# A change to a kernel

A Trainium2 kernel in Tile for eight cores. Each change is traced through the code before it is run; then its result is given, and at the end why.

## The inputs

From the reference program:

~~~python
D_MODEL = 1024
BATCH = 1
SEQ = 1024
DEPTH = 1
EPS = 1e-6
SSM_WIDTH = 512
SSM_GROUP = 16
SSM_GROUPS = SSM_WIDTH // SSM_GROUP
SSM_STATE = 64
DT_MIN = 1e-3
DT_MAX = 1e-1
NSA_HEADS = 8
NSA_KV_HEADS = 2
GQA_RATIO = NSA_HEADS // NSA_KV_HEADS
HEAD_DIM = 64
NSA_WIDTH = NSA_HEADS * HEAD_DIM
KV_WIDTH = NSA_KV_HEADS * HEAD_DIM
CMP_LEN = 32
CMP_STRIDE = 16
CMP_HIDDEN = 256
SLC_LEN = 64
N_SEL = 16
N_LOCAL = 2
WINDOW = 512
Q_BLOCK = 128
BIG = 1e4
REL_BUCKETS = 32
REL_MAX_DIST = 128
D_FF = -(-8 * D_MODEL // (3 * 256)) * 256
IN_SIZES = [SSM_WIDTH, NSA_WIDTH] + [KV_WIDTH] * 6 + [3 * NSA_HEADS, 2 * D_MODEL]
IN_COLS = sum(IN_SIZES)
IN_SPLITS = [int(v) for v in np.cumsum(IN_SIZES)[:-1]]
kernel_name = "hybrid_s5_nsa_gated_block"
~~~

The reference program's inputs, by name, type and shape, before any split over the cores:

~~~text
x: bfloat16 [1, 1024, 1024]
norm_mix_g: bfloat16 [1, 1024]
w_in: bfloat16 [1, 1024, 3864]
ssm_a_re: bfloat16 [1, 32, 64]
ssm_a_im: bfloat16 [1, 32, 64]
ssm_log_dt: bfloat16 [1, 32]
ssm_b_re: bfloat16 [1, 32, 64, 16]
ssm_b_im: bfloat16 [1, 32, 64, 16]
ssm_c_re: bfloat16 [1, 32, 16, 64]
ssm_c_im: bfloat16 [1, 32, 16, 64]
ssm_d: bfloat16 [1, 512]
ssm_w_glu: bfloat16 [1, 512, 512]
w_up_ssm: bfloat16 [1, 512, 1024]
cmp_pos_k: bfloat16 [1, 32, 64]
cmp_pos_v: bfloat16 [1, 32, 64]
cmp_w1_k: bfloat16 [1, 2048, 256]
cmp_w2_k: bfloat16 [1, 256, 64]
cmp_w1_v: bfloat16 [1, 2048, 256]
cmp_w2_v: bfloat16 [1, 256, 64]
rel_bias: bfloat16 [32, 8]
w_up_nsa: bfloat16 [1, 512, 1024]
w_out: bfloat16 [1, 1024, 1024]
norm_ffn_g: bfloat16 [1, 1024]
w_ffn_gate: bfloat16 [1, 1024, 2816]
w_ffn_up: bfloat16 [1, 1024, 2816]
w_ffn_down: bfloat16 [1, 2816, 1024]
norm_final_g: bfloat16 [1024]
~~~

## The kernel

This version passes the check below. Parts that the changes do not touch are left out, as marked.

~~~python
import math
import numpy as np
import ml_dtypes
import concourse.bass as bass
from concourse import mybir, replica_groups
from concourse.replica_groups import PhysicalAddress
BF = mybir.dt.bfloat16
F32 = mybir.dt.float32
AF = mybir.ActivationFunctionType
OP = mybir.AluOpType
AX = mybir.AxisListType
NEG = -1e30
TWO_PI = 2.0 * math.pi
MAGIC = 12582912.0
EPS = 1e-6
GROUPS = [list(range(8))]
SBUF_BYTES = 207 * 1024
S5_BYTES = 52 * 1024
def input_shard_spec():
    a = ("core_a", "core_b", "hbm")
    return {
        "x": (None, a, None),
# ... lines 23 to 37 left out
def _bucket(d):
    n = np.maximum(d, 0)
    nf = np.maximum(n, 1).astype(np.float32)
    large = 16 + (np.log(nf / np.float32(16)) / np.float32(math.log(128 / 16)) * np.float32(16)).astype(np.int32)
    large = np.minimum(large, 31)
    return np.where(n < 16, n, large)
def _onehot(d):
    oh = np.zeros((33, d.size), np.float32)
    b = _bucket(d)
    ok = d >= 0
    oh[b[ok], np.nonzero(ok)[0]] += 1.0
    oh[31, ok] -= 1.0
    oh[32, ~ok] = 1.0
    return oh
def _bf(a):
    return np.ascontiguousarray(a).astype(ml_dtypes.bfloat16)
def kernel(tc, ins, outs):
    nc = tc.nc
    V, S, P, T, D = nc.vector, nc.scalar, nc.gpsimd, nc.tensor, nc.sync
# ... lines 57 to 83 left out
    with (
        tc.sbuf_pool(name="all", bufs=1) as kp,
        tc.tile_pool(name="dram", bufs=1, space=bass.MemoryType.DRAM) as dp,
        tc.psum_pool(name="psb", bufs=2) as pb,
        tc.psum_pool(name="pss", bufs=4) as pss,
    ):
        def big(nm):
            return pb.tile([128, 1024], F32, name=nm, tag="big")
        def sm(nm, dt=F32):
            return pss.tile([128, 512 if dt == F32 else 1024], dt, name=nm, tag="sm")
        plan = {"phase": 0.0, "s5": 0.0}
        arenas = {"main": (0, SBUF_BYTES - S5_BYTES, []), "s5": (SBUF_BYTES - S5_BYTES, SBUF_BYTES, [])}
        def room(shape, dt, arena="main"):
            lo_, hi_, tiles = arenas[arena]
            n = int(np.prod(shape[1:])) * (4 if dt == F32 else 2)
            n = (n + 31) // 32 * 32
            at = lo_
            for lo, hi in sorted((o, o + s_) for o, s_, e_ in tiles if e_ >= plan["s5" if arena == "s5" else "phase"]) + [(hi_, hi_)]:
                if lo - at >= n:
                    return at, n
                at = max(at, hi)
            return None, n
        def sb(shape, dt, nm, end=9, arena="main"):
            off, n = room(shape, dt, arena)
            assert off is not None, (nm, n, plan["phase"])
            arenas[arena][2].append((off, n, end))
            return kp.tile(shape, dt, name=nm, offset=off, tag="at_" + nm, bufs=1)
        def phase(p):
            plan["phase"] = p
# ... lines 113 to 120 left out
        with tc.collective(replica_groups=GROUPS, shared_outs=[t_[:] for t_ in (kk, vv, qq, uq, hg, z, oall)], sems=7) as cc:
            sems = list(cc.sems)
            def exchange(dst, src, **pattern):
                sem = sems.pop(0)
                inc = cc.remote_dma_broadcast_einops(dst, src, remote_sem=sem, **pattern)
                cc.wait_inc(sem, inc, acquire=[dst])
            def a2a(dst, src, pattern):
                exchange(dst, src, rearrange=pattern)
# ... lines 129 to 131 left out
            def bulk(out, in_, depth=2, after=None):
                d_ = D.dma_start(out=out, in_=in_)
                if after is not None:
                    tc.add_manual_dep(d_.ins, after.ins.name, mybir.DependencyInfo(mybir.DependencyClass.Sync, mybir.DependencyReason.DATA), reason="bulk start")
                if len(chain) >= depth:
                    tc.add_manual_dep(d_.ins, chain[-depth].ins.name, mybir.DependencyInfo(mybir.DependencyClass.Sync, mybir.DependencyReason.DATA), reason="bulk chain")
                chain.append(d_)
# ... lines 139 to 154 left out
            CC = sb([64, 256], BF, "CC", 3.9)
# ... lines 156 to 212 left out
            def rstd_of(src, nm, junk):
                ss = sb([128, 1], F32, "ss_" + nm)
                S.activation(junk, src, AF.Square, accum_out=ss[:])
                ms = sb([128, 1], F32, "ms_" + nm)
                V.tensor_scalar(ms[:], ss[:], 1.0 / 1024, EPS, OP.mult, OP.add)
                r = sb([128, 1], F32, "r_" + nm)
                P.tensor_tensor(r[:], ms[:], mhalf[:], OP.pow)
                return r
# ... lines 221 to 233 left out
            d_gs = nc.inline_tensor(np.concatenate([np.tile(np.array([[1.0, 0.0]], np.float32), (4 * 128, 1)),
                                                    np.tile(np.array([[0.0, 1.0]], np.float32), (4 * 128, 1))]), name="c_gsel")
# ... lines 236 to 241 left out
            def load_gu(c):
                w_ = 384 if c < 3 else 256
                t_ = sb([128, 2, 8, w_], BF, "wgu%d" % c, 9, arena="s5")
                wgu.append(t_)
                for e, v_ in enumerate((wgr, wur)):
                    bulk(t_[:, e], v_[:, :, 384 * c:384 * c + w_])
            def load_d(c):
                n = 4 if c < 2 else 3
                t_ = sb([128, n, 1024], BF, "wd%d" % c, 9, arena="s5" if c == 0 else "main")
                wdt.append(t_)
                for e in range(0, n, 2):
                    f = min(e + 2, n)
                    bulk(t_[:, e:f], wdr[:, 4 * c + e:4 * c + f])
            def sf(shape, nm, dt=F32):
                return sb(shape, dt, nm, 4, arena="s5")
            s5v = {}
            def s5_setup():
                are, aim = lam[:, 0:4], lam[:, 4:8]
                sh3 = [128, 4, 16]
                def rnd(dst, src, E=V):
                    k_ = sf(list(dst.shape), "rk%d" % rnd.n)
                    rnd.n += 1
                    E.tensor_scalar(k_[:], src, MAGIC, None, OP.add)
                    E.tensor_scalar(k_[:], k_[:], MAGIC, None, OP.subtract)
                    E.tensor_tensor(dst, src, k_[:], OP.subtract)
# ... lines 267 to 311 left out
                R_ = sf(sh3, "R_", BF)
                I_ = sf(sh3, "I_", BF)
# ... lines 314 to 323 left out
                def cplx(nm, i0, n, a_, b_2, op, E):
                    o = sf([128, 4, n, 16], nm, BF)
                    sh = [128, 4, n, 16]
                    u1, u2 = (c_[:, 0:64 * n].rearrange("p (g n c) -> p g n c", g=4, n=n) for c_ in cpl[E])
                    E.tensor_tensor(u1, R_[:, :, i0:i0 + n].unsqueeze(3).to_broadcast(sh), a_[:].unsqueeze(2).to_broadcast(sh), OP.mult)
                    E.tensor_tensor(u2, I_[:, :, i0:i0 + n].unsqueeze(3).to_broadcast(sh), b_2[:].unsqueeze(2).to_broadcast(sh), OP.mult)
                    E.tensor_tensor(o[:], u1, u2, op)
                    return o
# ... lines 332 to 364 left out
                CB = cplx("CB", 8, 8, Cb, Ca, OP.subtract, P)
                yield
                PB = cplx("PB", 7, 8, bs, bx, OP.add, V)
                PBx = cplx("PBx", 7, 8, bx, bs, OP.subtract, P)
                CA = cplx("CA", 0, 16, Ca, Cb, OP.add, P)
# ... lines 370 to 380 left out
                PT = sf([128, 8, 128], "PT", BF)
# ... lines 382 to 393 left out
                MT = sf([128, 4, 128], "MT", BF)
# ... lines 395 to 397 left out
            def s5_run():
                uqf = uq[:].rearrange("p r t -> p (r t)")
                uqs = uqf.rearrange("p (j s) -> p s j", s=8)
                psU = sm("ps_U")
                for g in range(4):
                    for b in range(8):
                        T.matmul(psU[:, 128 * g:128 * g + 128], wselt[:, g, 112 - 16 * b:240 - 16 * b], uqs[:, 7 - b],
                                 start=(b == 0), stop=(b == 7))
                U = sf([128, 4, 128], "U", BF)
                S.copy(U[:].rearrange("p g j -> p (g j)"), psU[:])
                yield
                PT, rho, CA, CB, cosT, sinT = (s5v[n] for n in ("PT", "rho", "CA", "CB", "cosT", "sinT"))
                psX0 = sm("ps_X0")
                psX1 = sm("ps_X1")
                for g in range(4):
                    T.matmul(psX0[:, 128 * g:128 * g + 128], PT[:, g], U[:, g], start=True, stop=True)
                for g in range(4):
                    T.matmul(psX1[:, 128 * g:128 * g + 128], PT[:, 4 + g], U[:, g], start=True, stop=True)
                W1 = sf([128, 512], "W1")
                W2 = sf([128, 512], "W2")
                V.tensor_tensor(W1[:], cosT, psX0[:], OP.mult)
                V.tensor_tensor(W2[:], sinT, psX1[:], OP.mult)
                yield
                V.tensor_tensor(W1[:], W1[:], W2[:], OP.subtract)
                G = sf([128, 512], "G")
                V.tensor_tensor_scan(G[:], rho[:].rearrange("p g j -> p (g j)"), W1[:], 0.0, OP.mult, OP.add)
                Gv = G[:].rearrange("p (g j) -> p g j", g=4)
                P.tensor_tensor(Gc[:, :, 1:129], Gv, cosT.rearrange("p (g j) -> p g j", g=4), OP.mult)
                P.tensor_tensor(Gs[:, :, 1:129], Gv, sinT.rearrange("p (g j) -> p g j", g=4), OP.mult)
                yield
                psY = sm("ps_Y")
                for g in range(4):
                    o = psY[:, 128 * g:128 * g + 128]
                    T.matmul(o, U[:, g], s5v["MT"][:, g], start=True, stop=False)
                    T.matmul(o, Gc[:, g, 0:128], CA[:, g, 8:16].rearrange("p n c -> p (n c)"), start=False, stop=False)
                    T.matmul(o, Gs[:, g, 0:128], CB[:, g].rearrange("p n c -> p (n c)"), start=False, stop=True)
                y32 = W2
                S.copy(y32[:], psY[:])
                yield
                y2 = W1
                P.tensor_tensor(y2[:], y32[:], y32[:], OP.mult)
                P.tensor_scalar(y2[:], y2[:], 0.044715, 1.0, OP.mult, OP.add)
                P.tensor_tensor(y2[:], y2[:], y32[:], OP.mult)
                yield
                S.activation(y2[:], y2[:], AF.Tanh, scale=math.sqrt(2.0 / math.pi))
                V.tensor_scalar(y32[:], y32[:], 0.5, None, OP.mult)
                yield
                zsend = sb([128, 8, 64], BF, "zsend", 4, arena="s5")
                for g in range(4):
                    V.scalar_tensor_tensor(zsend[:, :, 16 * g:16 * g + 16], y2[:, 128 * g:128 * g + 128].rearrange("p (t c) -> p t c", t=8), 1.0,
                                           y32[:, 128 * g:128 * g + 128].rearrange("p (t c) -> p t c", t=8), OP.add, OP.mult)
                a2a(z[:], zsend[:], "R (S j) t f -> S (j t) R f")
                plan["s5"] = 4.5
                for c in range(4):
                    load_gu(c)
                load_d(0)
            setup = s5_setup()
            def step(n, gen=setup):
                for _ in range(n):
                    next(gen, None)
# ... lines 458 to 513 left out
            drow = dp.tile([1, 752], BF, name="drow")
# ... lines 515 to 520 left out
            def q_mm(ks):
                for k in ks:
                    for hl in range(2):
                        T.matmul(pq[:], (hhi, hlo)[hl][:, k], wq[:, k], start=(hl == 0 and k == 0), stop=(hl == 1 and k == 7))
# ... lines 525 to 574 left out
            a2a(uq[:], usend[:], "R p S f -> S p R f")
            step(1)
            wbr = []
            for t in range(4):
                t_ = sb([128, 8, 512], BF, "wbr%d" % t, 4)
                for h in range(2):
                    bulk(t_[:, 4 * h:4 * h + 4], wr[:, 4 * h:4 * h + 4, 1816 + 512 * t:1816 + 512 * t + 512], after=u_last if t == 0 else None)
                wbr.append(t_)
            psp_ = sm("ps_pos", BF)
            T.transpose(psp_[:, 0:32], post[:], ident[0:32, 0:32])
            posT = sb([128, 32], BF, "posT", 2)
            V.tensor_copy(posT[:], psp_[:, 0:32])
            phase(1)
            r05 = sb([128, 1], F32, "r05")
            V.tensor_scalar(r05[:], r1[:], 0.5, None, OP.mult)
            gT = sb([128, 4, 512], BF, "gT", 5)
            gat = sb([128, 8, 3], F32, "gat", 4)
            S.activation(gat[:, :, 2:3], vv[:, :, 128:129], AF.Tanh, scale=0.5)
            S.activation(gat[:, :, 0:2], vv[:, :, 129:131], AF.Tanh, scale=0.5)
            V.tensor_scalar(gat[:], gat[:], 0.5, 0.5, OP.mult, OP.add)
            osend = sb([128, 8, 64], BF, "osend", 4)
            sums = sb([128, 8, 3], F32, "sums", 4)
            mx = sb([128, 8, 3], F32, "mx", 4)
            obuf = sb([128, 8, 192], F32, "obuf", 4)
            eP = [sb([128, 1024], BF, "eP%d" % b, 4) for b in range(3)]
            pTs = [sb([128, 1024], BF, "pTs%d" % b, 4) for b in range(3)]
            eC = sb([128, 8, 64], BF, "eC", 4)
            pCT = sb([128, 4, 128], BF, "pCT", 4)
            st = {}
            phase(2.5)
            wglu = sb([128, 4, 512], BF, "wglu", 5)
            bulk(wglu[:], ins["ssm_w_glu"][0].rearrange("(k p) n -> p k n", p=128))
            wus = sb([128, 4, 1024], BF, "wus", 5)
            wun = sb([128, 4, 1024], BF, "wun", 5)
            wout = sb([128, 8, 1024], BF, "wout", 5)
            for t_, nm, n in ((wus, "w_up_ssm", 4), (wun, "w_up_nsa", 4), (wout, "w_out", 8)):
                v_ = ins[nm][0].rearrange("(k p) n -> p k n", p=128)
                for k in range(0, n, 2):
                    bulk(t_[:, k:k + 2], v_[:, k:k + 2])
            def scores(ps, i, t, j0):
                first, second = [], []
                for b0 in range(j0, i + 1, 4):
                    b1 = min(b0 + 4, i + 1)
                    o = ps[:, 128 * (b0 - j0):128 * (b1 - j0)]
                    first.append((o, qq[:, i], kk[:, b0:b1, t], True, False))
                    for j in range(b0, b1):
                        oj = ps[:, 128 * (j - j0):128 * (j - j0) + 128]
                        if j == i - 1 and j + 1 < b1:
                            first.append((ps[:, 128 * (j - j0):128 * (j - j0) + 256], jmat, hk[:, 0:256], False, False))
                        elif j == i - 1:
                            first.append((oj, jmat, hk[:, 0:128], False, False))
                        elif j == i and j == b0:
                            first.append((oj, jmat, hk[:, 128:256], False, False))
                        if t == 1 and i - j == 4:
                            first.append((oj, jmat, h4, False, False))
                    second.append((o, qsw[:, i], kk[:, b0:b1, t], False, True))
                for o_, a, b, st_, sp_ in first + second:
                    T.matmul(o_, a, b, start=st_, stop=sp_, skip_group_check=True)
            def stage1(u, i, t):
                j0 = 0 if t == 0 else max(0, i - 4)
                n = i + 1 - j0
                ps = big("pS")
                scores(ps, i, t, j0)
                V.tensor_reduce(mx[:, i, t:t + 1], ps[:, 0:128 * n], axis=AX.X, op=OP.max, negate=True)
                st[u] = (ps, j0, n)
            def exps(u, i, t):
                ps, j0, n = st[u]
                S.activation(eP[u % 3][:, 0:128 * n], ps[:, 0:128 * n], AF.Exp, bias=mx[:, i, t:t + 1], accum_out=sums[:, i, t:t + 1])
            def flip(u, i, t):
                ps, j0, n = st[u]
                pt = sm("pT", BF)
                for e in range(n):
                    T.transpose(pt[:, 128 * e:128 * e + 128], eP[u % 3][:, 128 * e:128 * e + 128], ident)
                (S.copy if t == 0 else V.tensor_copy)(pTs[u % 3][:, 0:128 * n], pt[:, 0:128 * n])
            def pv(u, i, t):
                ps, j0, n = st.pop(u)
                if t == 0:
                    st[i, "o"] = sm("pO")
                pO = st[i, "o"]
                for e in range(n):
                    T.matmul(pO[:, 64 * t:64 * t + 64], pTs[u % 3][:, 128 * e:128 * e + 128], vv[:, j0 + e, 64 * t:64 * t + 64], start=(e == 0), stop=(e == n - 1))
                if t == 1:
                    S.copy(obuf[:, i, 0:128], pO[:, 0:128])
            def combine(i0):
                sl = sums[:, i0:i0 + 4]
                V.tensor_scalar(sl, sl, 1e-30, None, OP.max)
                V.reciprocal(sl, sl)
                V.tensor_tensor(sl, sl, gat[:, i0:i0 + 4], OP.mult)
                ob = obuf[:, i0:i0 + 4].rearrange("p i (t c) -> p i t c", t=3)
                V.tensor_tensor(ob, ob, sl.unsqueeze(3).to_broadcast([128, 4, 3, 64]), OP.mult)
                V.tensor_tensor(ob[:, :, 0], ob[:, :, 0], ob[:, :, 1], OP.add)
                V.tensor_tensor(osend[:, i0:i0 + 4], ob[:, :, 0], ob[:, :, 2], OP.add)
            def compress():
                psh = sm("ps_hb")
                for l in range(32):
                    T.matmul(psh[:, 0:1], w1bd[:, l], posT[:, l:l + 1], start=(l == 0), stop=(l == 31))
                yield
                hb = sb([128, 1], F32, "hb", 4)
                V.tensor_copy(hb[:], psh[:, 0:1])
                psc = sm("ps_c")
                for l in range(32):
                    T.matmul(psc[:, 64 * (l // 16):64 * (l // 16) + 64], w1bd[:, l], kk[:, :, 2, l % 16:128:16], start=(l % 16 == 0), stop=(l % 16 == 15))
                yield
                hx1 = sb([128, 64], F32, "hx1", 4)
                S.activation(hx1[:], psc[:, 0:64], AF.Identity, bias=hb[:])
                V.tensor_tensor(hx[:, 0:63], psc[:, 65:128], hx1[:, 0:63], OP.add)
                hy = sb([128, 64], F32, "hy", 4)
                V.tensor_tensor(hy[:], hx[:], hx[:], OP.mult)
                V.tensor_scalar(hy[:], hy[:], 0.044715, 1.0, OP.mult, OP.add)
                V.tensor_tensor(hy[:], hy[:], hx[:], OP.mult)
                S.activation(hy[:], hy[:], AF.Tanh, scale=math.sqrt(2.0 / math.pi))
                yield
                V.tensor_scalar(hx[:], hx[:], 0.5, None, OP.mult)
                hs = sb([128, 64], BF, "hs", 4)
                V.scalar_tensor_tensor(hs[:], hy[:], 1.0, hx[:], OP.add, OP.mult)
                exchange(hg[:], hs[:], repeat="R p f -> S p R f")
                yield
                for g in range(2):
                    P.tensor_scalar(w2m[0:64, 4 * g:4 * g + 4, 0:64], w2r[0:64], gsel[0:64, g:g + 1], None, OP.mult)
                    P.tensor_scalar(w2m[0:64, 4 * g:4 * g + 4, 64:128], w2r[0:64], gsel[0:64, g:g + 1], None, OP.mult)
                    P.tensor_scalar(w2m[64:128, 4 * g:4 * g + 4, 128:192], w2r[64:128], gsel[64:128, g:g + 1], None, OP.mult)
                yield
            def cmp_branch():
                yield from compress()
                hgd = sb([128, 8, 2, 64], BF, "hgd", 4)
                V.tensor_copy(hgd[:], hg[:].unsqueeze(2).to_broadcast([128, 8, 2, 64]))
                psk2 = sm("ps_kc")
                for r in range(8):
                    T.matmul(psk2[:, 0:64], w2m[:, r, 0:128], hg[:, r], start=(r == 0), stop=(r == 7))
                for r in range(8):
                    T.matmul(psk2[:, 64:128], hgd[:, r].rearrange("p a n -> p (a n)"), w2m[:, r, 128:192], start=(r == 0), stop=(r == 7))
                kch = sb([128, 64], BF, "kch", 4)
                V.tensor_copy(kch[:, 0:63], psk2[:, 0:63])
                V.tensor_copy(kct[0:64, 0:63], kch[0:64, 0:63])
                V.tensor_tensor(kct[64:128, 0:63], psk2[64:128, 0:63], kch[64:128, 0:63], OP.subtract)
                V.tensor_copy(vct[0:64, 0], psk2[0:64, 64:128])
                V.tensor_copy(vct[64:128, 1], psk2[64:128, 64:128])
                yield
                pc = sm("pC")
                for i in range(8):
                    o = pc[:, 64 * i:64 * i + 64]
                    T.matmul(o, qq[:, i], kct[:], start=True, stop=False)
                    T.matmul(o, qsw[:, i], kct[:], start=False, stop=False)
                    T.matmul(o, fz[:], selc[:, 56 - 8 * i:120 - 8 * i], start=False, stop=True)
                V.tensor_reduce(mx[:, :, 2], pc[:].rearrange("p (i n) -> p i n", i=8), axis=AX.X, op=OP.max, negate=True)
                V.tensor_scalar(mx[:, :, 2], mx[:, :, 2], 1e20, None, OP.min)
                for i in range(8):
                    S.activation(eC[:, i], pc[:, 64 * i:64 * i + 64], AF.Exp, bias=mx[:, i, 2:3], accum_out=sums[:, i, 2:3])
                yield
                ptc = sm("pTc", BF)
                for i in range(4):
                    T.transpose(ptc[:, 128 * i:128 * i + 128], eC[:, 2 * i:2 * i + 2].rearrange("p a n -> p (a n)"), ident)
                V.tensor_copy(pCT[:].rearrange("p a n -> p (a n)"), ptc[:, 0:512])
                yield
                poc = sm("pOc")
                for i in range(8):
                    T.matmul(poc[:, 64 * i:64 * i + 64], pCT[:, i // 2], vct[:, i % 2], start=True, stop=True)
                S.copy(obuf[:, :, 128:192], poc[:].rearrange("p (i c) -> p i c", i=8))
                yield
            def tok_t(src, nm):
                p_ = sm("pt_" + nm, BF)
                o = sb([128, 4, 128], BF, nm, 9)
                for k in range(4):
                    T.transpose(p_[:, 128 * k:128 * k + 128], src[:, 128 * k:128 * k + 128], ident)
                V.tensor_copy(o[:].rearrange("p k t -> p (k t)"), p_[:, 0:512])
                return o
            ztl = {}
            def z_tail():
                zT = tok_t(z[:].rearrange("p r f -> p (r f)"), "zT")
                pgl = sm("pgl")
                for m in range(4):
                    for k in range(4):
                        T.matmul(pgl[:, 128 * m:128 * m + 128], wglu[:, k, 128 * m:128 * m + 128], zT[:, k], start=(k == 0), stop=(k == 3))
                gl = sb([128, 512], BF, "gl", 9)
                S.activation(gl[:], pgl[:], AF.Tanh, scale=0.5)
                yield
                z2 = sb([128, 4, 128], BF, "z2", 9)
                V.scalar_tensor_tensor(z2[:].rearrange("p k t -> p (k t)"), gl[:], 1.0, zT[:].rearrange("p k t -> p (k t)"), OP.add, OP.mult)
                yield
                ta = sb([128, 2, 512], F32, "ta", 9)
                tb_ = sb([128, 2, 512], F32, "tb_", 9)
                tt = sb([128, 2, 512], BF, "tt", 9)
                for n in range(2):
                    pa = sm("pa")
                    for k in range(4):
                        T.matmul(pa[:], z2[:, k], wus[:, k, 512 * n:512 * n + 512], start=(k == 0), stop=(k == 3))
                    V.scalar_tensor_tensor(ta[:, n], gT[:, n], 1.0, pa[:], OP.add, OP.mult)
                    yield
                ztl.update(ta=ta, tb_=tb_, tt=tt)
            def gates():
                for qd in range(4):
                    pg = sm("pg")
                    for h in range(2):
                        for k in range(4 * h, 4 * h + 4):
                            T.matmul(pg[:], hhi[:, k], wbr[qd][:, k], start=(k == 0), stop=(k == 7))
                        if h == 1:
                            S.activation(gT[:, qd], pg[:], AF.Tanh, scale=r05[:])
                        yield
            units = [(i, t) for i in range(7, -1, -1) for t in range(2)]
            gens = {"s": setup, "r": s5_run(), "c": cmp_branch(), "g": gates(), "z": z_tail()}
            plan_it = ['s r', 's c', 'r c', 'r c', 's r', 'c r', 'r', 'r', 'r c', '', 'c g', 'c g', 'c g z', 'c z g', 'z g', 'z g', 'z g', 'z g']
            nu = len(units)
            for u in range(nu + 2):
                if u < nu:
                    stage1(u, *units[u])
                if 0 <= u - 1 < nu:
                    flip(u - 1, *units[u - 1])
                if u < nu:
                    exps(u, *units[u])
                if u >= 2:
                    pv(u - 2, *units[u - 2])
                for g in plan_it[u].replace(" ", ""):
                    next(gens[g], None)
                if u == 14:
                    combine(4)
            combine(0)
            a2a(oall[:], osend[:], "R p S f -> S p R f")
            for g in 'zzz':
                next(gens[g], None)
            phase(4.5)
            load_d(1)
            load_d(2)
            gffn = sb([128, 8], BF, "gffn")
            D.dma_start(out=gffn[:], in_=ins["norm_ffn_g"][0].rearrange("(p k) -> p k", k=8))
            gfin = sb([128, 1024], BF, "gfin", 9)
            D.dma_start(out=gfin[:], in_=bass.AP(ins["norm_final_g"], 0, [[0, 128], [1, 1024]]))
            hTx = sb([128, 8, 128], BF, "hTx")
            part = sb([128, 1024], BF, "part")
            fin = [sb([128, 1024], BF, "fin%d" % r) for r in range(7)]
            for t_ in fin:
                P.memset(t_[:], 0.0)
            order.__exit__(None, None, None)
        phase(5)
        with tc.collective(replica_groups=GROUPS, shared_outs=[hTx[:], part[:]] + [t_[:] for t_ in fin], sems=9) as c2:
            oT = tok_t(oall[:].rearrange("p r f -> p (r f)"), "oT")
            ta, tb_, tt = (ztl[n] for n in ("ta", "tb_", "tt"))
            tT = sb([128, 8, 128], BF, "tT", 9)
            for n in range(2):
                pn = sm("pn")
                for k in range(4):
                    T.matmul(pn[:], oT[:, k], wun[:, k, 512 * n:512 * n + 512], start=(k == 0), stop=(k == 3))
                V.scalar_tensor_tensor(tb_[:, n], gT[:, 2 + n], 1.0, pn[:], OP.add, OP.mult)
                V.scalar_tensor_tensor(tt[:, n], ta[:, n], 0.5, tb_[:, n], OP.mult, OP.add)
                ptt = sm("ptt", BF)
                for k in range(4):
                    T.transpose(ptt[:, 128 * k:128 * k + 128], tt[:, n, 128 * k:128 * k + 128], ident)
                S.copy(tT[:, 4 * n:4 * n + 4].rearrange("p k t -> p (k t)"), ptt[:, 0:512])
            pw = big("pw")
            x1 = sb([128, 1024], F32, "x1", 9)
            for n in range(2):
                for k in range(8):
                    T.matmul(pw[:, 512 * n:512 * n + 512], tT[:, k], wout[:, k, 512 * n:512 * n + 512], start=(k == 0), stop=(k == 7))
                V.scalar_tensor_tensor(x1[:, 512 * n:512 * n + 512], pw[:, 512 * n:512 * n + 512], 0.5, x[:, 512 * n:512 * n + 512], OP.mult, OP.add)
            r2 = rstd_of(x1[:], "ffn", xn[:])
            h2 = sb([128, 1024], BF, "h2", 9)
            V.tensor_scalar(h2[:], x1[:], r2[:], None, OP.mult)
            h2v = h2[:].rearrange("t (p k) -> t k p", k=8)
            hT2 = sb([128, 8, 128], BF, "hT2", 9)
            ps2 = sm("ps_h2", BF)
            ps2v = ps2[:].rearrange("p (k t) -> p k t", k=8)
            for k in range(8):
                T.transpose(ps2v[:, k], h2v[:, k], ident)
            for hh in range(2):
                V.tensor_tensor(hT2[:, 4 * hh:4 * hh + 4], ps2v[:, 4 * hh:4 * hh + 4],
                                gffn[:, 4 * hh:4 * hh + 4].unsqueeze(2).to_broadcast([128, 4, 128]), OP.mult)
            def to_peer(dst, src, sem):
                for arm in tc.SwitchCoreId([mybir.EngineType.Pool], n=128):
                    to = replica_groups.get_hbm_peer(arm.pa)
                    c2.remote_dma(dst, src, remote_sem=c2.sems[sem], pid=to.peer_pid, routing_id=to.peer_routing_id, dma_engine_mask=to.peer_dma_mask)
                c2.wait_inc(c2.sems[sem], 16, acquire=[dst])
            to_peer(hTx[:], hT2[:], 0)
            act = [sb([128, 11, 128], BF, "act%d" % b, 9) for b in range(2)]
            def gate_up(src, dst):
                for m0 in range(0, 11, 2):
                    nb = min(2, 11 - m0)
                    pf = sm("pf")
                    for e in range(2):
                        for b in range(nb):
                            m = m0 + b
                            for k in range(8):
                                T.matmul(pf[:, 256 * e + 128 * b:256 * e + 128 * b + 128], wgu[m // 3][:, e, k, 128 * (m % 3):128 * (m % 3) + 128], src[:, k],
                                         start=(k == 0), stop=(k == 7))
                    w_ = 128 * nb
                    tg = tgs[(m0 // 2) % 2]
                    t2 = t2s[(m0 // 2) % 2]
                    S.activation(tg[:, 0:w_], pf[:, 0:w_], AF.Tanh, scale=0.5)
                    V.scalar_tensor_tensor(t2[:, 0:w_], tg[:, 0:w_], 1.0, pf[:, 0:w_], OP.add, OP.mult)
                    V.tensor_tensor(dst[:, m0:m0 + nb].rearrange("p m t -> p (m t)"), t2[:, 0:w_], pf[:, 256:256 + w_], OP.mult)
            def down(a_):
                pd = [sm("pd%d" % n) for n in range(2)]
                for n in range(2):
                    for m in range(11):
                        T.matmul(pd[n][:], a_[:, m], wdt[m // 4][:, m % 4, 512 * n:512 * n + 512], start=(m == 0), stop=(m == 10))
                return pd
            tgs = [sb([128, 256], F32, "tg%d" % b) for b in range(2)]
            t2s = [sb([128, 256], F32, "t2_%d" % b) for b in range(2)]
            gate_up(hT2, act[0])
            gate_up(hTx, act[1])
            pdx = down(act[1])
            psend = sb([128, 1024], BF, "psend")
            S.activation(psend[:, 0:512], pdx[0][:], AF.Copy, scale=0.5)
            V.tensor_scalar(psend[:, 512:1024], pdx[1][:], 0.5, None, OP.mult)
            to_peer(part[:], psend[:], 1)
            pd = down(act[0])
            x2 = sb([128, 1024], F32, "x2", 9)
            ss3 = sb([128, 2], F32, "ss3")
            xg = sb([128, 1024], F32, "xg", 9)
            for n in range(2):
                h_ = slice(512 * n, 512 * n + 512)
                V.tensor_tensor(x1[:, h_], x1[:, h_], part[:, h_], OP.add)
            for n in range(2):
                h_ = slice(512 * n, 512 * n + 512)
                V.scalar_tensor_tensor(x2[:, h_], pd[n][:], 0.5, x1[:, h_], OP.mult, OP.add)
                S.activation(xn[:, h_], x2[:, h_], AF.Square, accum_out=ss3[:, n:n + 1])
            ms3 = sb([128, 1], F32, "ms3")
            V.tensor_scalar(ms3[:], ss3[:, 0:1], ss3[:, 1:2], None, OP.add)
            V.tensor_scalar(ms3[:], ms3[:], 1.0 / 1024, EPS, OP.mult, OP.add)
            r3 = sb([128, 1], F32, "r3")
            P.tensor_tensor(r3[:], ms3[:], mhalf[:], OP.pow)
            V.tensor_tensor(xg[:], x2[:], gfin[:], OP.mult)
            yo = sb([128, 1024], BF, "yo", 9)
            V.tensor_scalar(yo[:, 0:640], xg[:, 0:640], r3[:], None, OP.mult)
            S.activation(yo[:, 640:1024], xg[:, 640:1024], AF.Copy, scale=r3[:])
            for arm in tc.SwitchCoreId([mybir.EngineType.Pool], n=256):
                rank = arm.logical % 8
                if rank == 0:
                    for r in range(1, 8):
                        src = replica_groups.logical_to_physical_core_id(arm.logical + r, arm.node_id_4)
                        mask_ = replica_groups.get_dma_mask_from_physical(src, arm.pa.phys)
                        c2.wait_inc(c2.sems[1 + r], bin(mask_).count("1"), acquire=[fin[r - 1][:]])
                else:
                    to = PhysicalAddress.from_phys(replica_groups.logical_to_physical_core_id(arm.logical - rank, arm.node_id_4))
                    c2.remote_dma(fin[rank - 1][:], yo[:], remote_sem=c2.sems[1 + rank], pid=to.pnc, routing_id=to.rid,
                                  dma_engine_mask=replica_groups.get_dma_mask_from_physical(arm.pa.phys, to.phys))
        D.dma_start(out=outs[0][0, 0:128], in_=yo[:])
        for r in range(1, 8):
            D.dma_start(out=outs[0][0, 128 * r:128 * r + 128], in_=fin[r - 1][:])
~~~

## The check

Each version is built for the chip and then run in the instruction-level simulator with its race detector on. The run must end, and the outputs must be finite and agree with the reference within bounds. A version can fail by a data race, a semaphore race, a deadlock, NaN or inf, wrong values, a read of memory that it has not written, or a refusal by the build. The simulator fills memory that was never written with NaN and refuses most reads of bytes that still belong to an earlier tile. Tile gives a tile its slot at its first write; tiles of one tag take their slots in the order in which the code first writes them, while other ready work may be reordered; a deadlock over slots is found when the kernel is built.

## Change 1, to the kernel above

~~~diff
--- before.py
+++ after.py
@@ -772,7 +772,7 @@
                         yield
             units = [(i, t) for i in range(7, -1, -1) for t in range(2)]
             gens = {"s": setup, "r": s5_run(), "c": cmp_branch(), "g": gates(), "z": z_tail()}
-            plan_it = ['s r', 's c', 'r c', 'r c', 's r', 'c r', 'r', 'r', 'r c', '', 'c g', 'c g', 'c g z', 'c z g', 'z g', 'z g', 'z g', 'z g']
+            plan_it = ['s c', 's r c', '', 's r', 'r c', 'r c', '', 'g r', 'g r c', 'g', 'g r', 'g r c', 'c', 'c z', 'c z', 'z', 'z', 'z g']
             nu = len(units)
             for u in range(nu + 2):
                 if u < nu:
@@ -789,7 +789,7 @@
                     combine(4)
             combine(0)
             a2a(oall[:], osend[:], "R p S f -> S p R f")
-            for g in 'zzz':
+            for g in 'ggg':
                 next(gens[g], None)
             phase(4.5)
             load_d(1)
~~~

### Trace

1. Hunks.
 - Hunk 1 replaces `plan_it`, which says at which `u` the generators s (setup), r (`s5_run`), c (`cmp_branch`), g (`gates`) and z (`z_tail`) advance. It touches the order of allocation in the s5 arena, the PSUM tag `sm` (4 slots), the order of the hg and z exchanges, and the producers of `gT`, `sums`, `obuf` and `ztl`.
 - Hunk 2 turns the three advances after the `oall` exchange from z into g. It touches `pg`, `gT`, `wbr` and `hhi`.

2. Length and counts. `range(nu + 2)` is 18 trips and the new list has 18 entries.
 - s: u0, u1, u3, which is 3 as before.
 - r: u1, 3, 4, 5, 7, 8, 10, 11. `s5_run` has 6 yields, so the 7th advance (u10) sends z and the 8th is empty.
 - c: u0, 1, 4, 5, 8, 11, 12, 13, 14. `compress` has 5 yields and the rest 4, so 9 do all the work.
 - z: u13 to u17. Four yields, and the fifth advance runs `ztl.update(...)`, so 5 suffice.
 - g: u7, 8, 9, 10, 11, 17 plus three is 9, against 8 yields. All complete.

3. Does r read `s5v` too early? `PT, rho, CA, CB, cosT, sinT = (s5v[n] ...)` runs in r2 at u3, where `'s r'` puts s3 first; `s5v["MT"]` is read in r4 at u5. The old plan ran r2 after s2 and r4 after s3. The setup is partly left out, but each read now follows at least as many setup advances. Closed.

4. s5 arena. U is now allocated after s2, and MT before W1, W2 and G. `sf` gives every tile end 4, and the printed value of `plan["s5"]` stays 0.0 until r7, so no printed tile's room is reused earlier; the set is the same, only permuted. After `plan["s5"] = 4.5` the weights need 3 × 12288 + 8192 + 8192 = 53248 bytes, exactly 52 × 1024, as before. r7 moves later (u7 to u10), which moves the overwrite of old tiles later too.

5. Is `gT` written before z reads it? gT[0] is written by g2 at u8 and gT[1] by g4 at u10. z3 and z4 read them at u15 and u16. gT[2] is written at u17 and gT[3] in the second advance of `'ggg'`; `gT[:, 2 + n]` is read in the second collective. `hhi` and `wbr` are read before `phase(4.5)`, and `wbr` has end 4, so the planner has not yet given its bytes away. Later tiles there wait for the matmuls through tracked releases. Closed.

6. `combine(4)` at u14 needs the compressed branch: sums column 2 from c7 (u12) and obuf columns 128:192 from c9. c9 is at u14, the same trip. The loop over `plan_it[u]` stands before `if u == 14: combine(4)`, so the copy is written first in code and the dependency is tracked. Units 0 to 7 finished `pv` at u9. This is tight, but holds.

7. z and hg. c4 at u5 pops hg's semaphore, r7 at u10 pops z's, and `oall` follows; the old order was the same. z1 at u13 reads z after r7. hg is read at c6, u11. All cores run the same order, so each send stands before the waits that need it.

8. Slots of `sm`: which tiles live across trips?
 - `ps_hb` u0 to u1, and `ps_c` u1 to u4. At u3, `ps_X0` and `ps_X1` join `ps_c`; both are read in r2.
 - `pO` lives from each even u≥2 to the next u.
 - `pg` is opened by g5 at u11 and closed only at u17: six trips.
 
 Can the long `pg` starve the tag? At u12 the holders are pg and pO, with pT and pC the third and fourth; pT is freed by its copy and pC by exps of the same step. At u13 pO closes; `pTc`, `pt_zT` and `pgl` are each freed within their step. At u14 and u16 pg and pO leave two slots for pT and then poc or pa. At most two are held across trips, and slots come from the free pool.
 
 As for a cycle through the data: the second half of pg needs only `hhi` and `wbr`, and its activation `r05`, none of which depends on a later `sm` tile. Closed.

9. Accumulation in pg spans u11 to u17 with start at k=0 and stop at k=7. The Trainium skill's PSUM page says a starting matmul clears the written-bits of its whole bank on the quadrants it writes, which would break an open sum if another group started in the same bank and quadrant. A 512-column fp32 `sm` tile fills one bank, so no other live tile starts there.

10. `ggg` after the `oall` send: T and S work only, touching neither `osend` nor `oall`, so the Pool wait blocks nothing it needs.

11. Weighing: no fault is found. The riskiest new access is `pg` kept open from u11 to u17; it closes because at most two `sm` slots are held across trips. Second is c9 at u14, closed by the generator loop standing before `combine(4)`. The unseen setup lines leave some doubt. The forecast is that the version passes.

Verdict before the run: it passes the check (chance of passing: 86 in 100).

### Result

The version passed the check.

## Why change 1 passed

A near version read memory that it had not written, or went out of bounds:

~~~text
concourse.bass_interp.WorkerFailure: Worker process crashed during simulation: 1 (exit code 1), 2 (exit code 1), 3 (exit code 1), 4 (exit code 1), 5 (exit code 1), 6 (exit code 1), 8 (exit code 1)
Worker 1 raised RuntimeError: Attempt to read data for sbuf tensor obuf_515 (id: 122) accessed memory that's potentially conflicting with
- wkv_135 (line 110, id: 21)
(The other workers' errors are in this exception's `raised`, and on stderr.)
~~~

From that version to this one:

~~~diff
--- before.py
+++ after.py
@@ -773,5 +773,5 @@
             units = [(i, t) for i in range(7, -1, -1) for t in range(2)]
             gens = {"s": setup, "r": s5_run(), "c": cmp_branch(), "g": gates(), "z": z_tail()}
-            plan_it = ['s c', 's r c', '', 's r', 'r c', 'r c', '', 'g r', 'g r', 'g', 'g r', 'g r c', 'c', 'c z', 'c z', 'z', 'z', 'z g']
+            plan_it = ['s c', 's r c', '', 's r', 'r c', 'r c', '', 'g r', 'g r c', 'g', 'g r', 'g r c', 'c', 'c z', 'c z', 'z', 'z', 'z g']
             nu = len(units)
             for u in range(nu + 2):
~~~

`cmp_branch()` has nine segments: five end at the yields of `compress()`, four at its own. Only the ninth writes the third part of the output buffer: `S.copy(obuf[:, :, 128:192], ...)`. `combine` reads all three parts, in `V.tensor_tensor(ob, ob, sl...)` and then `ob[:, :, 2]`. A generator that is advanced too seldom raises nothing: it is left suspended at its last yield, and the code after that yield is never traced.

The new `plan_it` advances c at u = 0, 1, 4, 5, 8, 11, 12, 13, 14: nine times. The ninth falls on u14, and the loop over `plan_it[u]` stands before `if u == 14: combine(4)`. So the copy precedes the read in code, and Tile tracks the dependency.

The near version has `'g r'` at u8 instead of `'g r c'`. c then gets eight advances; the last, at u14, stops after `pCT`. Columns 128:192 of `obuf` are never written, in `combine(4)` or in `combine(0)`. The message says that a read of `obuf_515` touched bytes potentially conflicting with `wkv_135`: the space planner had placed `obuf` over that earlier tile. The message does not name the instruction; it is likely `V.tensor_tensor(ob, ob, sl...)` in `combine(4)`. The rule is the check's: it refuses most reads of bytes that still belong to an earlier tile.

On a chip. No chip run of this version is shown, and a pass in the simulator leaves that open.

The trace in hindsight. Steps 2 and 6 decided it: nine c advances, with c9 at u14 written before `combine(4)` in the same trip. The near version lacks exactly one of these nine.

Step 10 is false in "the Pool wait blocks nothing it needs": `cc.wait_inc` as called in `exchange` executes nothing and holds no engine, so it puts no Pool wait there.

The other counts hold on recount: r7 at u10, eight g yields, five z advances, 53248 bytes of weights. The pass also settles the doubt over `pg` held from u11 to u17. Steps 3 and 4 rested partly on the left-out lines of `s5_setup`.

To carry over. When a schedule string drives generators through `next(gen, None)`, count each generator's advances against its yields plus any work after the last one, and check that the advance doing the final write comes before the first reader.
